# A change to a kernel

A Trainium2 kernel in Tile. Each change is traced through the code before it is run; then its result is given, and at the end why.

## The inputs

From the reference program:

~~~python
D_MODEL = 2048
BATCH = 1
SEQ = 256
DEPTH = 2
NORM_EPS = 1e-6
MLSTM_HEADS = 8
MLSTM_DQK = D_MODEL // 16
MLSTM_DV = D_MODEL // 8
MLSTM_CHUNK = 64
SSD_D_INNER = D_MODEL
SSD_HEADDIM = 64
SSD_HEADS = SSD_D_INNER // SSD_HEADDIM
SSD_STATE = 128
SSD_GROUPS = 8
SSD_CONV = 4
SSD_CHUNK = 128
ATTN_HEADS = 16
ATTN_HEAD_DIM = D_MODEL // ATTN_HEADS
MOBA_BLOCK = 256
MOBA_TOPK = 3
MOBA_Q_CHUNK = 16
ROPE_THETA = 10000.0
D_FF = (8 * D_MODEL + 3 * 256 - 1) // (3 * 256) * 256
MLSTM_QK_W = MLSTM_HEADS * MLSTM_DQK
MLSTM_V_W = MLSTM_HEADS * MLSTM_DV
SSD_BC_W = SSD_GROUPS * SSD_STATE
SSD_XBC_W = SSD_D_INNER + 2 * SSD_BC_W
IN_SPLITS = (MLSTM_QK_W, MLSTM_QK_W, MLSTM_V_W, MLSTM_V_W, MLSTM_HEADS, MLSTM_HEADS,
             SSD_D_INNER, SSD_XBC_W, SSD_HEADS)
IN_COLS = sum(IN_SPLITS)
MIX_W = MLSTM_V_W + SSD_D_INNER
kernel_name = 'hybrid_mlstm_ssd_moba_block'
~~~

The reference program's inputs, by name, type and shape:

~~~text
x: float32 [1, 256, 2048]
l0_norm_mix: float32 [2048]
l0_w_in: float32 [2048, 12336]
l0_mlstm_gate_bias: float32 [16]
l0_mlstm_norm: float32 [2048]
l0_ssd_conv_w: float32 [4, 4096]
l0_ssd_conv_b: float32 [4096]
l0_ssd_dt_bias: float32 [32]
l0_ssd_a_log: float32 [32]
l0_ssd_d: float32 [32]
l0_ssd_norm: float32 [2048]
l0_w_out: float32 [4096, 2048]
l0_norm_ffn: float32 [2048]
l0_ffn_gate: float32 [2048, 5632]
l0_ffn_up: float32 [2048, 5632]
l0_ffn_down: float32 [5632, 2048]
l1_norm_mix: float32 [2048]
l1_w_qkv: float32 [2048, 6144]
l1_w_o: float32 [2048, 2048]
l1_norm_ffn: float32 [2048]
l1_ffn_gate: float32 [2048, 5632]
l1_ffn_up: float32 [2048, 5632]
l1_ffn_down: float32 [5632, 2048]
final_norm: float32 [2048]
~~~

## The kernel

This version passes the check below. Parts that the changes do not touch are left out, as marked.

~~~python
from contextlib import ExitStack
import numpy as np
import concourse.bass as bass
import concourse.tile as tile
from concourse import mybir
from concourse._compat import with_exitstack
F32 = mybir.dt.float32
F32R = mybir.dt.float32r
AF = mybir.ActivationFunctionType
OP = mybir.AluOpType
AX = mybir.AxisListType
PSUM = bass.MemoryType.PSUM
DRAM = bass.MemoryType.DRAM
P = 128
T = 256
NT = T // P
D = 2048
KD = D // P
DFF = 5632
STRIP = 512
KC = 2
EPS = 1e-6
NEG = -1e30
MH, MDK, MDV = 8, 128, 256
SH, SHD, SG = 32, 64, 8
AH, AHD = 16, 128
C_Q, C_K, C_V, C_O, C_I, C_F, C_Z, C_X, C_B, C_C, C_DT = (
    0, 1024, 2048, 4096, 6144, 6152, 6160, 8208, 10256, 11280, 12304)
WARM = (8, 8)
SPACE = {"raw": 6, "sum": 2, "wh": 6, "wl": 6, "xa": 8, "sk": 3, "s": 9, "vh": 2}
PLAN = {
    "bc": "PPPPPPPP", "xz": "PPPPPPPP", "qk0": "PPPPPPPP", "w1": ("PSPSPSPP", "PSPSPSPP"),
    "v0": "PPPSPSPP", "o": "PPPSPSPP", "qk1": "PPPSPSPP", "v1": "PPPSPSPP", "w2": ("PPPSPSPP", "PPPSPSPP"),
    "x": "PSPSPSPP", "x0": "PPPSPSPP", "down4": ("PSPSPSPP", "PSPSPSPP"), "down3": ("PSPSPP", "PPPSPP"),
    "av0": "PPPSPSPP", "aq": "PPPSPSPP", "av1": "PPPSPSPP", "wo": ("PPPPPPPP", "PPPSPSPP"),
}
def _host_constants():
    idx = np.arange(P)
    ident = np.eye(P, dtype=np.float32)
    tri = np.where(idx[None, :] >= idx[:, None], 0.0, NEG).astype(np.float32)
    upto = np.ascontiguousarray(tri.T)
    mask_ls = np.concatenate([upto, np.zeros((P, P), np.float32), upto], axis=1)
    half = AHD // 2
    expo = -np.arange(half, dtype=np.float32) / np.float32(half)
    inv = np.power(10000.0, expo.astype(np.float64)).astype(np.float32)
    ang = (np.arange(T, dtype=np.float32)[:, None] * inv[None, :]).astype(np.float64)
    cos, sin = np.cos(ang).astype(np.float32), np.sin(ang).astype(np.float32)
    by_tok = np.stack([cos, -sin, sin], axis=1).reshape(NT, P, 3 * half)
    rope = np.ascontiguousarray(by_tok.transpose(1, 0, 2).reshape(P, NT * 3 * half))
    return {"ident": ident, "mask_sl": tri, "mask_ls": mask_ls, "rope": rope}
@with_exitstack
def hybrid_trunk(ctx: ExitStack, tc: tile.TileContext, a: dict, out: bass.AP):
    nc = tc.nc
    def pool(name, **kw):
        return ctx.enter_context(tc.tile_pool(name=name, bufs=1, **kw))
    pad = pool("pad")
    pad.tile([P, 32], F32, name="pad")
    big = pool("big")
    cst = pool("cst")
    sml = pool("sml")
    tmp = pool("tmp")
    psm = pool("psm", space=PSUM)
    drp = pool("drp", space=DRAM)
    x_in = a["x"][0]
    out2 = out[0]
    def home(tag):
        return lambda shape, name, dt=F32: big.tile(shape, dt, tag=tag, name=name, bufs=SPACE[tag])
    xa_home, sk_home, s_home, vh_home = home("xa"), home("sk"), home("s"), home("vh")
    def t2(shape, name, dt=F32):
        return tmp.tile(shape, dt, tag="tmp", name=name, bufs=9)
    def tiny(shape, tag):
        return sml.tile(shape, F32, tag=tag, name=tag, bufs=2)
    turn = [0]
    AUX = (6, 7, 4, 5)
    def bank(i, name):
        return psm.tile([P, 512], F32, tag=f"b{i}", name=name)
    def aux_bank(name):
        turn[0] += 1
        return bank(AUX[(turn[0] - 1) % len(AUX)], name)
    ones = cst.tile([P, P], F32, name="ones")
    nc.gpsimd.memset(ones, 1.0)
    xin = [big.tile([P, D], F32, tag="xr", name=f"xin{t}", bufs=2) for t in range(NT)]
    def load_x(lo, n):
        for t in range(NT):
            nc.sync.dma_start(xin[t][:, lo:lo + n], x_in[t * P:(t + 1) * P, lo:lo + n])
    load_x(0, T)
    rows = cst.tile([P, P], F32, name="rows")
    by_row = lambda nm: a[nm].rearrange("(a b) -> a b", b=P)
    nc.scalar.dma_start(rows[:16, :], by_row("l0_norm_mix"))
    def warm_up(n):
        b = aux_bank("warm")
        for _ in range(n):
            ins = nc.tensor.matmul(b[:, :P], ones, ones, start=True, stop=True).ins
        return ins
    ident = cst.tile([P, P], F32, name="ident")
    nc.scalar.dma_start(ident, a["ident"])
    pv = cst.tile([P, P], F32, name="pv")
    pr = aux_bank("p_rows")
    with tc.issue_after(warm_up(WARM[0])):
        rows_turned = nc.tensor.transpose(pr[:, :16], rows[:16, :], ident[:16, :16]).ins
    nc.vector.tensor_copy(pv[:, :16], pr[:, :16])
    G_MIX0, G_FFN0, G_MIX1, G_FFN1, G_ML, G_SS, G_CB = 0, 16, 32, 48, 64, 80, 96
    square = cst.tile([P, 1], F32, name="square")
    nc.scalar.activation(square, ones[:, :1], AF.Square)
    mhalf = cst.tile([P, 16], F32, name="mhalf")
    nc.gpsimd.memset(mhalf, -0.5)
    def rsqrt_mean(dst, src, n):
        m = tiny([P, 16], "rs")
        w = src.shape[-1]
        nc.vector.tensor_scalar(m[:, :w], src, 1.0 / n, EPS, op0=OP.mult, op1=OP.add)
        nc.gpsimd.tensor_tensor(dst, m[:, :w], mhalf[:, :w], op=OP.pow)
    def split(h, l, src, gain=None):
        if gain is None:
            nc.scalar.copy(h, src)
            nc.vector.tensor_sub(l, src, h.bitcast(F32))
        else:
            fresh[0] = nc.scalar.activation(h, src, AF.Copy, scale=gain).ins
            fresh[1] = nc.vector.scalar_tensor_tensor(l, src, gain, h.bitcast(F32), op0=OP.mult, op1=OP.subtract).ins
    last, cast, nth, fresh = [None], [None], [None], [None, None]
    clock = [0]
    held = [False]
    pending = []
    def later(wait, name, fn, *args):
        pending.append((clock[0] + wait, len(pending), name, fn, args))
    def run_until(keep):
        while pending:
            nxt = min(pending, key=lambda p: p[:2])
            if keep(nxt):
                break
            pending.remove(nxt)
            nxt[3](*nxt[4])
    def tick():
        clock[0] += 1
        run_until(lambda p: held[0] or p[0] > clock[0])
    def need(name):
        if any(q[2] == name for q in pending):
            assert not held[0], name
            run_until(lambda p: not any(q[2] == name for q in pending))
    class KT:
        def __init__(self, name, n, home, sums=None):
            self.name, self.pairs, self.home = name, [None] * (n // 2), home
            self.sums, self.sum_home = {}, sums or {}
        def pair(self, j):
            if self.pairs[j] is None:
                self.pairs[j] = self.home([P, 2, 2, T], f"{self.name}{j}", F32R)
            return self.pairs[j]
        def parts(self, k):
            need((self.name, k // 2))
            b = self.pair(k // 2)
            return b[:, k % 2, 0, :], b[:, k % 2, 1, :]
        def summed(self, j):
            need((self.name, j))
            if j not in self.sums:
                b = self.pair(j)
                xg = t2([P, 2, T], "xg")
                nc.vector.tensor_add(xg, b[:, :, 0, :].bitcast(F32), b[:, :, 1, :].bitcast(F32))
                self.sums[j] = activation_sums(xg, self.sum_home[j])
            return self.sums[j]
    def transpose_split(kt, j, src, gcol):
        b = kt.pair(j)
        pt = aux_bank("p_tr")
        for i in range(2):
            for t in range(NT):
                turned = nc.tensor.transpose(pt[:, i * T + t * P:i * T + (t + 1) * P], src[t][:, i * P:(i + 1) * P], ident)
        pair = pt.rearrange("p (a b) -> p a b", a=2)
        gains = None if gcol is None else [pv[:, gcol + 2 * j + i:gcol + 2 * j + i + 1] for i in range(2)]
        if j in kt.sums:
            xg = t2([P, 2, T], "xg")
            if gains is None:
                nc.scalar.copy(xg, pair)
            else:
                for i in range(2):
                    nc.scalar.activation(xg[:, i, :], pair[:, i, :], AF.Copy, scale=gains[i])
            split(b[:, :, 0, :], b[:, :, 1, :], xg)
            kt.sums[j] = activation_sums(xg, kt.sum_home[j])
        elif gains is None:
            split(b[:, :, 0, :], b[:, :, 1, :], pair)
        else:
            for i in range(2):
                split(b[:, i, 0, :], b[:, i, 1, :], pair[:, i, :], gains[i])
        return turned.ins
    def activation_sums(a, home):
        a11, a12, a21, a22 = a[:, 1, :P], a[:, 0, :P], a[:, 1, P:], a[:, 0, P:]
        sf = t2([P, 4, P], "sf")
        nc.vector.tensor_add(sf[:, 0, :], a21, a22)
        nc.vector.tensor_sub(sf[:, 2, :], a11, a21)
        nc.vector.tensor_sub(sf[:, 1, :], sf[:, 0, :], a11)
        nc.vector.tensor_sub(sf[:, 3, :], a12, sf[:, 1, :])
        sk = home([P, 4, 2, P], "sk", F32R)
        split(sk[:, :, 0, :], sk[:, :, 1, :], sf)
        return sk
    def turn_strip(kt, s, src, gcol, wait, step=0):
        for i in range(2):
            later(wait + i * step, (kt.name, 2 * s + i), transpose_split, kt, 2 * s + i,
                  [x[:, i * T:(i + 1) * T] for x in src], gcol)
    def weights(src, row, summed):
        raw = []
        for w, col in src:
            raw.append(home("raw")([P, 2, STRIP], "raw"))
            nc.sync.dma_start(raw[-1], w[row:row + 2 * P, col:col + STRIP].rearrange("(a p) f -> p a f", p=P))
        def parts(of, n=2):
            h = home("wh")([P, 2, STRIP], "wh", F32R)
            cast[0] = nc.scalar.copy(h[:, :n, :], of[:, :n, :]).ins
            return of, h, n
        def low(of, h, n):
            l = home("wl")([P, 2, STRIP], "wl", F32R)
            last[0] = nc.vector.tensor_sub(l[:, :n, :], of[:, :n, :], h[:, :n, :].bitcast(F32)).ins
            return [(h[:, i, :], l[:, i, :]) for i in range(n)]
        with tc.high_priority(offset=800), tc.issue_after(last[0]), tc.issue_after(cast[0]):
            if not summed:
                return [low(*parts(r)) for r in raw]
            a, b = raw
            sums = home("sum")([P, 2, STRIP], "sums")
            nc.vector.tensor_sub(sums[:, 0, :], b[:, 1, :], a[:, 1, :])
            pa = parts(a)
            nc.vector.tensor_sub(b[:, 1, :], b[:, 0, :], b[:, 1, :])
            pb = parts(b)
            nc.vector.tensor_sub(sums[:, 1, :], b[:, 0, :], sums[:, 0, :])
            b21, b11 = low(*pa)
            ps = parts(sums)
            nc.vector.tensor_sub(a[:, 0, :], a[:, 0, :], sums[:, 1, :])
            b22, t3 = low(*pb)
            pt = parts(a, 1)
            t1, t2_ = low(*ps)
            t4, = low(*pt)
            return b21, b11, b22, t3, t1, t2_, t4
    def block(src, kt, row, plan, after_sums=None, lead=1, ready=None, order=(0, 2, 1, 3)):
        n = len(plan)
        F = [None] * 4
        pre = None
        E = {}
        def add(dst, a, b, start, stop, **kw):
            (ah, al), (bh, bl) = a, b
            nc.tensor.matmul(dst, ah, bh, start=start, stop=False, **kw)
            nc.tensor.matmul(dst, ah, bl, start=False, stop=False, **kw)
            nth[0] = nc.tensor.matmul(dst, al, bh, start=False, stop=stop, **kw).ins
        first_s, last_s = plan.find("S"), plan.rfind("S")
        turn[0] = 0
        group = []
        for j in range(n):
            if plan[j] == "S":
                sk = kt.summed(j)
                held[0] = True
                b21, b11, b22, t3, t1, t2_, t4 = weights(src, row + 2 * j * P, True)
                tok = lambda k, t: tuple(x[:, t * P:(t + 1) * P] for x in kt.parts(k))
                k2, k1 = 2 * j, 2 * j + 1
                a11, a12, a22 = tok(k1, 0), tok(k2, 0), tok(k2, 1)
# ... lines 248 to 250 left out
                for p in (2, 1, 3, 7, 5, 6, 4):
                    if p in (2, 3, 4):
                        i = p - 2
                        fresh = F[i] is None
                        if fresh:
                            F[i] = bank(i, "acc_f")
                        add(F[i], *prod[p], start=fresh, stop=False)
                    else:
                        if p not in E:
                            E[p] = bank({1: 4, 7: 5, 5: 6, 6: 7}[p], "acc_e")
                        add(E[p], *prod[p], start=j == first_s, stop=j == last_s)
                if j == last_s:
                    pre = [t2([P, STRIP], "pre") for _ in range(4)]
                    p1, v, u3, w = pre
                    with tc.high_priority(offset=1600):
                        nc.scalar.copy(p1, E[1])
                        nc.vector.tensor_add(v, p1, E[6])
                        nc.vector.tensor_add(u3, v, E[7])
                        nc.vector.tensor_add(v, v, E[5])
                        nc.vector.tensor_add(w, u3, E[5])
                    if after_sums is not None:
                        after_sums(pre)
            else:
                group.append((j, weights(src, row + 2 * j * P, False)))
                if ready is not None:
                    ready(j, False)
                if len(group) < lead and j < n - 1 and n - j <= lead:
                    continue
                for i in order:
                    t, s = divmod(i, 2)
                    first = F[i] is None
                    if first:
                        F[i] = bank(i, "acc_f")
                    halves = (slice(0, T), slice(T, STRIP)) if lead > 1 and j == n - 1 and i == order[-1] else (slice(0, STRIP),)
                    for cs in halves:
                        for jj, w in group:
                            for kk in range(2):
                                xh, xl = kt.parts(2 * jj + kk)
                                ts = slice(t * P, (t + 1) * P)
                                add(F[i][:, cs], (xh[:, ts], xl[:, ts]), [v[:, cs] for v in w[s][kk]],
                                    start=first and jj == group[0][0] and kk == 0, stop=jj == n - 1 and kk == 1,
                                    skip_group_check=cs.start > 0)
                    if ready is not None and i == 1:
                        with tc.issue_after(nth[0]):
                            ready(j, True)
                group = []
            tick()
            if j == last_s:
                held[0] = False
        return F, pre
    def gathered(F, pre):
        for i in (0, 2, 1, 3):
            if pre is None:
                yield i // 2, i % 2, F[i]
            else:
                with tc.high_priority(offset=1600):
                    nc.vector.tensor_add(pre[i], pre[i], F[i])
                yield i // 2, i % 2, pre[i]
    def sumsq(acc, src):
        j = t2([P, src.shape[-1]], "sq")
        nc.scalar.activation(j, src, AF.Square, accum_out=acc)
    def norm_of(name, ss4):
        ss = tiny([P, NT], "ss")
        nc.vector.tensor_reduce(ss, ss4, axis=AX.X, op=OP.add)
        r = cst.tile([P, NT], F32, name="r" + name)
        rsqrt_mean(r, ss, D)
        return r
    w_in = a["l0_w_in"]
    xt0 = KT("xa", KD, xa_home, {j: s_home for j in range(KD // 2)})
    ss0 = cst.tile([P, NT, 4], F32, name="ss0")
    first_done = []
    def input_part(j):
        return transpose_split(xt0, j, [xin[t][:, j * T:(j + 1) * T] for t in range(NT)], G_MIX0)
    def input_ready(j, behind_products):
        if behind_products:
            if j < 7:
                with tc.high_priority(offset=1200):
                    input_part(j + 1)
            if j == 1:
                first_done.extend((cast[0], last[0], nth[0]))
        elif j == 0:
            load_x(T, T)
        elif j % 2 and j < 7:
            load_x((j + 1) * T, STRIP)
    def bc_block(s, ready=None):
        return block(((w_in, C_B + s * STRIP), (w_in, C_C + s * STRIP)), xt0, 0, PLAN["bc"], ready=ready)
    cb = {}
    bct = {}
    def conv_pair(dst, src, ch):
        pt = aux_bank("p_cv")
        for i in range(2):
            for t in range(NT):
                nc.tensor.transpose(pt[:, i * T + t * P:i * T + (t + 1) * P], src[t][:, i * P:(i + 1) * P], ident)
        cv = t2([P, 2, T], "cv")
        for i in range(2):
            ct = ch + i
            nc.scalar.activation(cv[:, i, :], pt[:, i * T:(i + 1) * T], AF.Identity, bias=convb[:, ct:ct + 1],
                                 scale=convw[:, 96 + ct:97 + ct])
        for i in range(2):
            ct = ch + i
            for tap in range(3):
                sh = 3 - tap
                nc.vector.scalar_tensor_tensor(cv[:, i, sh:], pt[:, i * T:(i + 1) * T - sh],
                                               convw[:, 32 * tap + ct:32 * tap + ct + 1], cv[:, i, sh:],
                                               op0=OP.mult, op1=OP.add)
        th = t2([P, 2, T], "thc")
        nc.scalar.activation(th, cv, AF.Tanh)
        nc.vector.scalar_tensor_tensor(dst, th, 1.0, cv, op0=OP.add, op1=OP.mult)
    def scaled(t, src, r):
        d = t2([P, STRIP], "tok")
        with tc.high_priority(offset=1600):
            nc.scalar.activation(d, src, AF.Copy, scale=r[:, t:t + 1])
        return d
    def bc_done(s, got):
        tok = {}
        for t, i, src in gathered(*got):
            tok[i, t] = scaled(t, src, r0_)
        for i, nm in enumerate("bc"):
            bct[s, i] = s_home([P, 4, T], f"{nm}T{s}")
            for j in range(2):
                later(1 + i, ("bc", s), conv_pair, bct[s, i][:, 2 * j:2 * j + 2, :],
                      [tok[i, t][:, j * T:(j + 1) * T] for t in range(NT)], 16 + 8 * i + 4 * s + 2 * j)
        for j in range(2):
            later(4 + j, "cb", cb_pair, s, j)
    def cb_pair(s, j):
        need(("bc", s))
        cb[2 * s + j] = s_home([P, 2, W3], "cb")
        for g in range(2):
            bT, cT = bct[s, 0][:, 2 * j + g, :], bct[s, 1][:, 2 * j + g, :]
            pcb = aux_bank("p_cb")
            nc.tensor.matmul(pcb[:, :T], bT[:, :P], cT, start=True, stop=True)
            nc.tensor.matmul(pcb[:, T:W3], bT[:, P:], cT[:, P:], start=True, stop=True)
            nc.scalar.copy(cb[2 * s + j][:, g, :], pcb[:, :W3])
    with tc.high_priority(offset=2000):
        with tc.issue_after(rows_turned):
            turned = input_part(0)
        cast[0], last[0] = fresh
        with tc.issue_after(turned):
            warm_up(WARM[1])
    FB = bc_block(0, input_ready)
    settled = ExitStack()
    for ins in first_done:
        settled.enter_context(tc.issue_after(ins))
    for c in range(4):
        for t in range(NT):
            sumsq(ss0[:, t, c:c + 1], xin[t][:, c * STRIP:(c + 1) * STRIP])
    r0_ = norm_of("0", ss0)
    pb = aux_bank("p_rb")
    for t in range(NT):
        dg = t2([P, P], "dg")
        nc.vector.tensor_scalar(dg, ident, r0_[:, t:t + 1], None, op0=OP.mult)
        nc.tensor.matmul(pb[:, t * P:(t + 1) * P], ones, dg, start=True, stop=True)
    rb0 = cst.tile([P, T], F32, name="rb0")
    nc.scalar.copy(rb0, pb[:, :T])
    rh0 = cst.tile([P, NT], F32, name="rh0")
    nc.vector.tensor_scalar(rh0, r0_, 0.5, None, op0=OP.mult)
    bc_done(0, FB)
    W3 = T + P
    mask_sl = cst.tile([P, P], F32, name="mask_sl")
    nc.gpsimd.dma_start(mask_sl, a["mask_sl"])
    r0 = 16
    for nm, n in (("l0_norm_ffn", 16), ("l1_norm_mix", 16), ("l1_norm_ffn", 16),
                  ("l0_mlstm_norm", 16), ("l0_ssd_norm", 16), ("l0_ssd_conv_b", 32)):
        nc.gpsimd.dma_start(rows[r0:r0 + n, :], by_row(nm))
        r0 += n
    pr = aux_bank("p_rows2")
    nc.tensor.transpose(pr[:, :P], rows, ident)
    nc.vector.tensor_copy(pv[:, 16:], pr[:, 16:P])
    gbias = cst.tile([96, 1], F32, name="gbias")
    alog = cst.tile([64, 1], F32, name="alog")
    nc.gpsimd.memset(gbias, 0.0)
    nc.gpsimd.memset(alog, 0.0)
    col1 = lambda v: v.rearrange("(a b) -> a b", b=1)
    nc.gpsimd.dma_start(gbias[0:8], col1(a["l0_mlstm_gate_bias"][8:16]))
    nc.gpsimd.dma_start(gbias[32:64], col1(a["l0_ssd_dt_bias"]))
    nc.gpsimd.dma_start(gbias[64:72], col1(a["l0_mlstm_gate_bias"][0:8]))
    nc.gpsimd.dma_start(alog[32:64], col1(a["l0_ssd_a_log"]))
    d_bc = cst.tile([P, SH], F32, name="d_bc")
    dsrc = a["l0_ssd_d"]
    nc.gpsimd.dma_start(d_bc, bass.AP(tensor=dsrc.tensor, offset=dsrc.offset, ap=[[0, P], [1, SH]]))
    cw_rows = t2([P, P], "cw_rows")
    nc.gpsimd.dma_start(cw_rows, a["l0_ssd_conv_w"].rearrange("j (c p) -> (j c) p", p=P))
    pcw = aux_bank("p_cw")
    nc.tensor.transpose(pcw[:, :P], cw_rows, ident)
    convw = cst.tile([P, P], F32, name="convw")
    nc.vector.tensor_scalar(convw, pcw[:, :P], 0.5, None, op0=OP.mult)
    convb = cst.tile([P, 32], F32, name="convb")
    nc.vector.tensor_scalar(convb, pv[:, G_CB:G_CB + 32], 0.5, None, op0=OP.mult)
    sgn = cst.tile([64, 1], F32, name="sgn")
    nc.gpsimd.memset(sgn[0:32], -1.0)
    nc.gpsimd.memset(sgn[32:64], 1.0)
    lam = cst.tile([64, 1], F32, name="lam")
    nc.scalar.activation(lam, alog, AF.Exp)
    nc.vector.tensor_scalar(lam, lam, -1.0, None, op0=OP.mult)
    wgp = []
    for half in range(2):
        wg = s_home([P, KD // 2, 96], "wg")
        nc.gpsimd.memset(wg, 0.0)
        for lo, c0, n in ((0, C_F, 8), (32, C_DT, 32), (64, C_I, 8)):
            nc.gpsimd.dma_start(wg[:, :, lo:lo + n],
                                w_in[half * D // 2:(half + 1) * D // 2, c0:c0 + n].rearrange("(a p) f -> p a f", p=P))
        wgh = s_home([P, KD // 2, 96], "wgh", F32R)
        wgl = s_home([P, KD // 2, 96], "wgl", F32R)
        split(wgh, wgl, wg)
        wgp.append((wgh, wgl))
    scr = drp.tile([SH + MH, T], F32, name="scr")
    cols = cst.tile([P, NT, P], F32, name="cols")
    ncols = cst.tile([P, NT, P], F32, name="ncols")
    colsrc = t2([P, T], "colsrc")
    CU, CCS, CDT, CEM = 0, 32, 64, 96
    def gate_chain():
        pg = aux_bank("p_gate")
        for k in range(KD):
            xh, xl = xt0.parts(k)
            wgh, wgl = wgp[k // 8]
            nc.tensor.matmul(pg[:96, :T], wgh[:, k % 8, :], xh, start=k == 0, stop=False)
            nc.tensor.matmul(pg[:96, :T], wgh[:, k % 8, :], xl, start=False, stop=False)
            nc.tensor.matmul(pg[:96, :T], wgl[:, k % 8, :], xh, start=False, stop=k == KD - 1)
        gate = t2([96, T], "gate")
        nc.vector.tensor_mul(gate, pg[:96, :T], rb0[:96])
        gv = t2([64, T], "gv")
        nc.vector.tensor_scalar(gv, gate[0:64], gbias[0:64], sgn, op0=OP.add, op1=OP.mult)
        u = t2([8, T], "u")
        nc.vector.tensor_scalar(u, gate[64:72], gbias[64:72], None, op0=OP.add)
        ab = t2([64, T], "ab")
        nc.vector.scalar_tensor_tensor(ab, gv, -1.0, gv, op0=OP.mult, op1=OP.max)
        nc.scalar.activation(ab, ab, AF.Exp, scale=-1.0)
        den = t2([64, T], "den")
        nc.vector.tensor_scalar(den, ab, 2.0, None, op0=OP.add)
        nc.vector.reciprocal(den, den)
        zz = sk_home([64, 4, T], "zz")
        z, z2, pp, sp = zz[:, 0, :], zz[:, 1, :], zz[:, 2, :], zz[:, 3, :]
        nc.vector.tensor_mul(z, ab, den)
        nc.vector.tensor_mul(z2, z, z)
        nc.vector.tensor_scalar(pp, z2, 1.0 / 17, None, op0=OP.mult)
        for n in (15, 13, 11, 9, 7, 5, 3):
            nc.vector.scalar_tensor_tensor(pp, pp, 1.0 / n, z2, op0=OP.add, op1=OP.mult)
        nc.vector.scalar_tensor_tensor(pp, pp, 1.0, z, op0=OP.add, op1=OP.mult)
        nc.vector.tensor_scalar(gv, gv, 0.0, None, op0=OP.max)
# ... lines 490 to 508 left out
    def gate_columns():
        pc = aux_bank("p_cols")
        for t in range(NT):
            nc.tensor.transpose(pc[:, t * P:(t + 1) * P], colsrc[:, t * P:(t + 1) * P], ident)
        nc.vector.tensor_copy(cols, pc[:, :T].rearrange("p (a b) -> p a b", a=NT))
        nc.vector.tensor_scalar(ncols, cols, -1.0, None, op0=OP.mult)
    settled.close()
    later(2, "gates", gate_chain)
    later(6, "gates", gate_columns)
    def decay_rows(first, home):
        need("gates")
        rb = home([P, 2, W3], "rows2")
        for lo, l0, n in ((0, 0, T), (T, P, P)):
            nc.gpsimd.dma_start(rb[:, :, lo:lo + n],
                                bass.AP(tensor=scr.tensor, offset=scr.offset + first * T + l0,
                                        ap=[[0, P], [T, 2], [1, n]]))
        for lo in (0, T):
            nc.vector.tensor_add(rb[:, :, lo:lo + P], rb[:, :, lo:lo + P],
                                 mask_sl[:, None, :].to_broadcast([P, 2, P]))
        return rb
    def decay(e, bias):
        nc.scalar.activation(e[:, :T], e[:, :T], AF.Exp, bias=bias[0])
        nc.scalar.activation(e[:, T:], e[:, T:], AF.Exp, bias=bias[1])
        return e
# ... lines 533 to 538 left out
        for t, i, src in gathered(*got):
# ... lines 540 to 552 left out
    def x_pair(s, j, tok, y):
        xs = t2([P, 2, T], "xs")
        conv_pair(xs, tok, 4 * s + 2 * j)
        px = aux_bank("p_xs")
        for t in range(NT):
            for i in range(2):
                nc.tensor.transpose(px[:, t * T + i * P:t * T + (i + 1) * P], xs[:, i, t * P:(t + 1) * P], ident)
        nc.scalar.copy(y[:, :, j * T:(j + 1) * T], px.rearrange("p (a b) -> p a b", a=NT))
    def ssd_decay(s, j, y, zg):
        need("cb")
        h0 = 8 * s + 2 * j
        es = decay_rows(MH + h0, s_home if j % 2 else sk_home)
        for hh in range(2):
            h = h0 + hh
            e = decay(es[:, hh, :], [ncols[:, t, CCS + h:CCS + h + 1] for t in range(NT)])
            for t, sl in ((0, slice(0, T)), (1, slice(T, W3))):
                nc.vector.scalar_tensor_tensor(e[:, sl], e[:, sl], cols[:, t, CDT + h:CDT + h + 1],
                                               cb[h // 8][:, (h // 4) % 2, sl], op0=OP.mult, op1=OP.mult)
        later(1, ("y", s), ssd_out, s, j, es, y, zg)
# ... lines 572 to 574 left out
        py = aux_bank("p_y")
# ... lines 576 to 591 left out
    def ssd_gate(s, g, y, zg):
        cs = slice(g * T, (g + 1) * T)
        nc.vector.tensor_mul(y[:, :, cs], y[:, :, cs], zg[:, :, cs])
        ssg = tiny([P, NT], "ssg")
        for t in range(NT):
            sumsq(ssg[:, t:t + 1], y[:, t, cs])
        rr = tiny([P, NT], "rrg")
        rsqrt_mean(rr, ssg, T)
        for t in range(NT):
            nc.scalar.activation(y[:, t, cs], y[:, t, cs], AF.Copy, scale=rr[:, t:t + 1])
        later(1, ("sx", 2 * s + g), transpose_split, sx, 2 * s + g, [y[:, t, cs] for t in range(NT)], G_SS)
# ... lines 603 to 605 left out
    def qk_done(g, got):
        tok = {}
        for t, i, src in gathered(*got):
# ... lines 609 to 613 left out
        for i in range(2):
            qk[g, i] = sk_home([P, 4, T], f"qk{i}")
            for j in range(2):
                later(1 + i, ("qk", g), qk_pair, qk[g, i][:, 2 * j:2 * j + 2, :],
                      [tok[i, t][:, j * T:(j + 1) * T] for t in range(NT)])
    def qk_pair(dst, src):
        pt = aux_bank("p_qt")
        for i in range(2):
            for t in range(NT):
                nc.tensor.transpose(pt[:, i * T + t * P:i * T + (t + 1) * P], src[t][:, i * P:(i + 1) * P], ident)
        nc.scalar.copy(dst, pt.rearrange("p (a b) -> p a b", a=2))
    mx = KT("mx", KD, s_home, {j: sk_home for j in range(KD // 2)})
    vh, em = {}, {}
    def qk_block(g, plan):
        qk_done(g, block(((w_in, C_Q + g * STRIP), (w_in, C_K + g * STRIP)), xt0, 0, plan))
    def v_block(g, plan, wait):
        for i in range(2):
            later(wait + i, ("e", g), mlstm_scores, g, i)
        got = block(((w_in, C_V + 2 * g * STRIP), (w_in, C_V + (2 * g + 1) * STRIP)), xt0, 0, plan)
        for i in range(2):
            vh[2 * g + i] = vh_home([P, NT, 2, MDV + 8], f"v{i}")[:, :, :, :MDV + 1]
            nc.gpsimd.memset(vh[2 * g + i][:, :, :, MDV:MDV + 1], 1.0)
        for t, i, src in gathered(*got):
            with tc.high_priority(offset=1600 if got[1] is None else 400):
                nc.scalar.activation(vh[2 * g + i][:, t, :, :MDV], src.rearrange("p (a b) -> p a b", a=2),
                                     AF.Copy, scale=r0_[:, t:t + 1])
    def mlstm_scores(g, i):
        need(("qk", g))
        es = decay_rows(4 * g + 2 * i, s_home)
        em[2 * g + i] = es
        for hh in range(2):
            h = 4 * g + 2 * i + hh
            e = decay(es[:, hh, :], [cols[:, t, CU + h:CU + h + 1] for t in range(NT)])
            qT, kT = qk[g, 0][:, 2 * i + hh, :], qk[g, 1][:, 2 * i + hh, :]
            ps = aux_bank("p_s")
            nc.tensor.matmul(ps[:, :T], kT[:, :P], qT, start=True, stop=True)
            nc.tensor.matmul(ps[:, T:W3], kT[:, P:], qT[:, P:], start=True, stop=True)
            nc.vector.scalar_tensor_tensor(e, ps[:, :W3], MDK ** -0.5, e, op0=OP.mult, op1=OP.mult)
# ... lines 652 to 664 left out
    def mlstm_norm(s):
# ... lines 666 to 680 left out
        for t in range(NT):
            for i in range(2):
                nc.scalar.activation(hm[:, t, i, :MDV], hm[:, t, i, :MDV], AF.Copy,
                                     scale=rr[:, 2 * t + i:2 * t + i + 1])
    def o_block(g, plan):
        for i in range(2):
            later(1 + i, ("hm", g), mlstm_out, 2 * g + i)
# ... lines 688 to 691 left out
        for t, i, src in gathered(*got):
# ... lines 693 to 699 left out
    xr_ = xin
    def project(w, row, kt, plans, done=None):
        for b in range(2):
            c0 = 2 * b * STRIP
            dst = [xr_[t][:, c0 + i * STRIP:c0 + (i + 1) * STRIP] for t in range(NT) for i in range(2)]
            got = block(((w, c0), (w, c0 + STRIP)), kt, row, plans[b])
            for t, i, src in gathered(*got):
                with tc.high_priority(offset=1600 if got[1] is None else 400):
                    nc.vector.tensor_add(dst[2 * t + i], dst[2 * t + i], src)
            if done is not None:
                for s in (2 * b, 2 * b + 1):
                    done(s)
    def next_x(name, gcol, sums, waits=(1, 2, 1, 2)):
        nx = KT("x" + name, KD, xa_home, sums)
        nx.sums = {j: None for j in sums}
        ss = cst.tile([P, NT, 4], F32, name="ss" + name)
        def done(s):
            cs = slice(s * STRIP, (s + 1) * STRIP)
            turn_strip(nx, s, [xr_[t][:, cs] for t in range(NT)], gcol, waits[s])
            for t in range(NT):
                sumsq(ss[:, t, s:s + 1], xr_[t][:, cs])
        return nx, ss, done
# ... lines 722 to 732 left out
    def ffn(xt, r, wg_, wu_, wd, name, finish, begin=None):
        def hidden(hT, i, s, plan):
            F, pre = block(((wg_, s * STRIP), (wu_, s * STRIP)), xt, 0, plan)
            got = {(t, i): src for t, i, src in gathered(F, pre)}
            hs = []
            for t in range(NT):
                g, u = got[t, 0], got[t, 1]
                h = t2([P, STRIP], "h")
                nc.scalar.activation(h, g, AF.Silu, scale=r[:, t:t + 1])
                nc.vector.scalar_tensor_tensor(h, u, r[:, t:t + 1], h, op0=OP.mult, op1=OP.mult)
                hs.append(h)
            turn_strip(hT, i, hs, None, 1)
        def down(hT, first, n, last):
            for q in range(2):
                c0 = 2 * q * STRIP
                dst = [xr_[t][:, c0 + n_ * STRIP:c0 + (n_ + 1) * STRIP] for t in range(NT) for n_ in range(2)]
                def add_all(what):
                    for d, x in zip(dst, what):
                        nc.vector.tensor_add(d, d, x)
                if last and begin is not None:
                    begin(2 * q)
                    begin(2 * q + 1)
                tail = last and q and name == "b"
                F, _ = block(((wd, c0), (wd, c0 + STRIP)), hT, first * STRIP, PLAN[f"down{n}"][q], add_all,
                             lead=2 if tail else 1, order=(0, 1, 2, 3) if tail else (0, 2, 1, 3))
                if tail:
                    finish_last(F)
                    continue
                with tc.high_priority(offset=1600):
                    add_all(F)
                if last:
                    for s in (2 * q, 2 * q + 1):
                        finish(s)
        first = 0
        for n in (4, 4, 3):
            over = s_home if n == 3 else sk_home
            hT = KT(f"h{name}{first}", 4 * n, s_home, {1: s_home, 3: over, 5: over})
            hT.sums = {j: None for j in range(2 * n) if "S" in [p[j] for p in PLAN[f"down{n}"]]}
            for i in range(n):
                hidden(hT, i, first + i, PLAN["x" if first + i else "x0"])
            down(hT, first, n, first + n == DFF // STRIP)
            first += n
    xt2, ss2, finish_ffn0 = next_x("2", G_MIX1, {1: sk_home, 3: sk_home, 5: sk_home})
    ffn(xt1, r1, a["l0_ffn_gate"], a["l0_ffn_up"], a["l0_ffn_down"], "a", finish_ffn0)
    HALF = AHD // 2
    rope = cst.tile([P, NT, 3, HALF], F32, name="rope")
    nc.gpsimd.tensor_copy(rope[:, 0, 0, 0:1], r1[:, 0:1])
    nc.scalar.dma_start(rope, a["rope"].rearrange("p (a b c) -> p a b c", a=NT, b=3))
    mask_ls = cst.tile([P, W3], F32, name="mask_ls")
# ... lines 782 to 788 left out
    scale = AHD ** -0.5
    parts = (slice(0, P), slice(P, W3))
    aq, av = {}, {}
    def rope_block(g, plan):
        F, pre = block(((w_qkv, g * STRIP), (w_qkv, D + g * STRIP)), xt2, 0, plan)
        tok = {}
        for t, i, src in gathered(F, pre):
# ... lines 796 to 810 left out
        for hh in range(4):
            later(3 + hh // 2, ("oh", g, hh // 2), attend, g, hh)
    def values(g, plan):
        F, pre = block(((w_qkv, 2 * D + 2 * g * STRIP), (w_qkv, 2 * D + (2 * g + 1) * STRIP)), xt2, 0, plan)
        for i in range(2):
            av[2 * g + i] = s_home([P, NT, STRIP], f"av{i}")
        for t, i, src in gathered(F, pre):
            with tc.high_priority(offset=1600 if pre is None else 400):
                nc.scalar.activation(av[2 * g + i][:, t, :], src, AF.Copy, scale=r2[:, t:t + 1])
    def attend(g, hh):
# ... lines 821 to 831 left out
        for i in range(2):
            nc.scalar.activation(pr_[:, parts[i]], pr_[:, parts[i]], AF.Exp, bias=mx_[:, i:i + 1], scale=scale,
                                 accum_out=mx_[:, 2 + i:3 + i])
        rs = tiny([P, 2], "rsx")
        nc.vector.reciprocal(rs, mx_[:, 2:4])
        for i in range(2):
            nc.scalar.activation(pr_[:, parts[i]], pr_[:, parts[i]], AF.Copy, scale=rs[:, i:i + 1])
        later(1, ("oh", g, hh // 2), attend_turn, g, hh, pr_)
    def attend_turn(g, hh, pr_):
        pt = aux_bank("p_pt")
        for j in range(3):
            nc.tensor.transpose(pt[:, j * P:(j + 1) * P], pr_[:, j * P:(j + 1) * P], ident)
        pT = t2([P, W3], "pT")
        nc.scalar.copy(pT, pt[:, :W3])
        later(1, ("o", 2 * g + hh // 2), attend_out, g, hh, pT)
    def attend_out(g, hh, pT):
        vv = av[g]
        po = aux_bank("p_o")
        hs = slice(hh * AHD, (hh + 1) * AHD)
        nc.tensor.matmul(po[:, :T], vv[:, 0, hs], pT[:, :T], start=True, stop=False)
        nc.tensor.matmul(po[:, P:T], vv[:, 1, hs], pT[:, T:], start=False, stop=True)
        ob = oT.pair(2 * g + hh // 2)
        split(ob[:, hh % 2, 0, :], ob[:, hh % 2, 1, :], po[:, :T])
    values(0, PLAN["av0"])
    rope_block(0, PLAN["aq"])
    rope_block(1, PLAN["aq"])
    values(1, PLAN["av1"])
    rope_block(2, PLAN["aq"])
    rope_block(3, PLAN["aq"])
    xt3, ss3, done3 = next_x("3", G_FFN1, {1: vh_home, 3: vh_home, 5: sk_home})
    project(a["l1_w_o"], 0, oT, PLAN["wo"], done3)
    r3 = norm_of("3", ss3)
    gain = {}
    def begin_ffn1(s):
        if s % 2 == 0:
            gain["pair"] = sk_home([P, 2, STRIP], "gf")
        gain[s] = gain["pair"][:, s % 2, :]
        fsrc = a["final_norm"]
        nc.scalar.dma_start(gain[s], bass.AP(tensor=fsrc.tensor, offset=fsrc.offset + s * STRIP, ap=[[0, P], [1, STRIP]]))
    ssf = [cst.tile([P, 5], F32, name=f"ssf{t}") for t in range(NT)]
    def finish_ffn1(s):
        cs = slice(s * STRIP, (s + 1) * STRIP)
        for t in range(NT):
            sumsq(ssf[t][:, s:s + 1], xr_[t][:, cs])
            nc.vector.tensor_mul(xr_[t][:, cs], xr_[t][:, cs], gain[s])
    def finish_last(F):
        for t in range(NT):
            for s in (2, 3):
                lo, f = s * STRIP, F[2 * t + s - 2]
                whole = t == 0 or s == 2
                for n, (cs, fs) in enumerate([(slice(lo, lo + STRIP), slice(0, STRIP))] if whole else
                                             [(slice(lo + i * T, lo + (i + 1) * T), slice(i * T, (i + 1) * T)) for i in range(2)]):
                    with tc.high_priority(offset=1600):
                        nc.vector.tensor_add(xr_[t][:, cs], xr_[t][:, cs], f[:, fs])
                    sumsq(ssf[t][:, s + n:s + n + 1], xr_[t][:, cs])
            ss = tiny([P, 1], "ss_f")
            nc.vector.tensor_reduce(ss, ssf[t][:, :4 + t], axis=AX.X, op=OP.add)
            rf = tiny([P, 1], "rf")
            rsqrt_mean(rf, ss, D)
            for c in range(4):
                cs = slice(c * STRIP, (c + 1) * STRIP)
                if c > 1:
                    nc.vector.scalar_tensor_tensor(xr_[t][:, cs], xr_[t][:, cs], rf, gain[c], op0=OP.mult, op1=OP.mult)
                else:
                    nc.scalar.activation(xr_[t][:, cs], xr_[t][:, cs], AF.Copy, scale=rf)
                (nc.sync if t else nc.scalar).dma_start(out2[t * P:(t + 1) * P, cs], xr_[t][:, cs])
    ffn(xt3, r3, a["l1_ffn_gate"], a["l1_ffn_up"], a["l1_ffn_down"], "b", finish_ffn1, begin_ffn1)
_INS = ['x', 'l0_norm_mix', 'l0_w_in', 'l0_mlstm_gate_bias', 'l0_mlstm_norm', 'l0_ssd_conv_w', 'l0_ssd_conv_b',
        'l0_ssd_dt_bias', 'l0_ssd_a_log', 'l0_ssd_d', 'l0_ssd_norm', 'l0_w_out', 'l0_norm_ffn', 'l0_ffn_gate',
        'l0_ffn_up', 'l0_ffn_down', 'l1_norm_mix', 'l1_w_qkv', 'l1_w_o', 'l1_norm_ffn', 'l1_ffn_gate', 'l1_ffn_up',
        'l1_ffn_down', 'final_norm']
_CONSTS = _host_constants()
def kernel(**inputs):
    import concourse.bacc as bacc
    from concourse.bass_utils import run_bass_kernel_spmd
    nc = bacc.Bacc("TRN2", target_bir_lowering=False, num_devices=1, dynamic_dma_scratch_size=8192)
    arrays, args = {}, {}
    for name, v in [(n, inputs[n]) for n in _INS] + list(_CONSTS.items()):
        v = np.ascontiguousarray(v)
        arrays[f"in_{name}"] = v
        args[name] = nc.dram_tensor(f"in_{name}", v.shape, mybir.dt.from_np(v.dtype), kind="ExternalInput").ap()
    out = nc.dram_tensor("out_0", (1, T, D), F32, kind="ExternalOutput").ap()
    with tile.TileContext(nc) as tc:
        hybrid_trunk(tc, args, out)
    r = run_bass_kernel_spmd(nc, [arrays], core_ids=[0])
    return r.results[0]["out_0"]
~~~

## The check

Each version is built for the chip and then run in the instruction-level simulator with its race detector on. The run must end, and the outputs must be finite and agree with the reference within bounds. A version can fail by a data race, a semaphore race, a deadlock, NaN or inf, wrong values, a read of memory that it has not written, or a refusal by the build. The simulator fills memory that was never written with NaN and refuses most reads of bytes that still belong to an earlier tile. Tile gives a tile its slot at its first write; tiles of one tag take their slots in the order in which the code first writes them, while other ready work may be reordered; a deadlock over slots is found when the kernel is built.

## Change 1, to the kernel above

~~~diff
--- before.py
+++ after.py
@@ -26,7 +26,7 @@
 AH, AHD = 16, 128
 C_Q, C_K, C_V, C_O, C_I, C_F, C_Z, C_X, C_B, C_C, C_DT = (
     0, 1024, 2048, 4096, 6144, 6152, 6160, 8208, 10256, 11280, 12304)
-WARM = (8, 8)
+WARM = (7, 8)
 SPACE = {"raw": 6, "sum": 2, "wh": 6, "wl": 6, "xa": 8, "sk": 3, "s": 9, "vh": 2}
 PLAN = {
     "bc": "PPPPPPPP", "xz": "PPPPPPPP", "qk0": "PPPPPPPP", "w1": ("PSPSPSPP", "PSPSPSPP"),
@@ -86,14 +86,14 @@
     load_x(0, T)
     rows = cst.tile([P, P], F32, name="rows")
     by_row = lambda nm: a[nm].rearrange("(a b) -> a b", b=P)
+    ident = cst.tile([P, P], F32, name="ident")
+    nc.scalar.dma_start(ident, a["ident"])
     nc.scalar.dma_start(rows[:16, :], by_row("l0_norm_mix"))
     def warm_up(n):
         b = aux_bank("warm")
         for _ in range(n):
             ins = nc.tensor.matmul(b[:, :P], ones, ones, start=True, stop=True).ins
         return ins
-    ident = cst.tile([P, P], F32, name="ident")
-    nc.scalar.dma_start(ident, a["ident"])
     pv = cst.tile([P, P], F32, name="pv")
     pr = aux_bank("p_rows")
     with tc.issue_after(warm_up(WARM[0])):
@@ -111,8 +111,8 @@
         nc.gpsimd.tensor_tensor(dst, m[:, :w], mhalf[:, :w], op=OP.pow)
     def split(h, l, src, gain=None):
         if gain is None:
-            nc.scalar.copy(h, src)
-            nc.vector.tensor_sub(l, src, h.bitcast(F32))
+            fresh[0] = nc.scalar.copy(h, src).ins
+            fresh[1] = nc.vector.tensor_sub(l, src, h.bitcast(F32)).ins
         else:
             fresh[0] = nc.scalar.activation(h, src, AF.Copy, scale=gain).ins
             fresh[1] = nc.vector.scalar_tensor_tensor(l, src, gain, h.bitcast(F32), op0=OP.mult, op1=OP.subtract).ins
@@ -224,7 +224,8 @@
             t1, t2_ = low(*ps)
             t4, = low(*pt)
             return b21, b11, b22, t3, t1, t2_, t4
-    def block(src, kt, row, plan, after_sums=None, lead=1, ready=None, order=(0, 2, 1, 3)):
+    def block(src, kt, row, plan, after_sums=None, lead=1, ready=None, order=(0, 2, 1, 3),
+              first_weights=None):
         n = len(plan)
         F = [None] * 4
         pre = None
@@ -271,7 +272,7 @@
                     if after_sums is not None:
                         after_sums(pre)
             else:
-                group.append((j, weights(src, row + 2 * j * P, False)))
+                group.append((j, first_weights if j == 0 and first_weights else weights(src, row + 2 * j * P, False)))
                 if ready is not None:
                     ready(j, False)
                 if len(group) < lead and j < n - 1 and n - j <= lead:
@@ -283,13 +284,17 @@
                         F[i] = bank(i, "acc_f")
                     halves = (slice(0, T), slice(T, STRIP)) if lead > 1 and j == n - 1 and i == order[-1] else (slice(0, STRIP),)
                     for cs in halves:
+                        apart = cs.start > 0
+                        if apart:
+                            F.append(bank(4, "acc_last"))
+                        dst = F[4][:, :T] if apart else F[i][:, cs]
                         for jj, w in group:
                             for kk in range(2):
                                 xh, xl = kt.parts(2 * jj + kk)
                                 ts = slice(t * P, (t + 1) * P)
-                                add(F[i][:, cs], (xh[:, ts], xl[:, ts]), [v[:, cs] for v in w[s][kk]],
-                                    start=first and jj == group[0][0] and kk == 0, stop=jj == n - 1 and kk == 1,
-                                    skip_group_check=cs.start > 0)
+                                add(dst, (xh[:, ts], xl[:, ts]), [v[:, cs] for v in w[s][kk]],
+                                    start=(first or apart) and jj == group[0][0] and kk == 0,
+                                    stop=jj == n - 1 and kk == 1)
                     if ready is not None and i == 1:
                         with tc.issue_after(nth[0]):
                             ready(j, True)
@@ -318,22 +323,62 @@
     w_in = a["l0_w_in"]
     xt0 = KT("xa", KD, xa_home, {j: s_home for j in range(KD // 2)})
     ss0 = cst.tile([P, NT, 4], F32, name="ss0")
-    first_done = []
-    def input_part(j):
+    marks = {}
+    def behind(j):
+        stack = ExitStack()
+        for ins in marks[j]:
+            stack.enter_context(tc.issue_after(ins))
+        return stack
+    def input_turn(j):
         return transpose_split(xt0, j, [xin[t][:, j * T:(j + 1) * T] for t in range(NT)], G_MIX0)
     def input_ready(j, behind_products):
         if behind_products:
             if j < 7:
                 with tc.high_priority(offset=1200):
-                    input_part(j + 1)
-            if j == 1:
-                first_done.extend((cast[0], last[0], nth[0]))
+                    input_turn(j + 1)
+            marks[j] = cast[0], last[0], nth[0]
         elif j == 0:
             load_x(T, T)
-        elif j % 2 and j < 7:
-            load_x((j + 1) * T, STRIP)
-    def bc_block(s, ready=None):
-        return block(((w_in, C_B + s * STRIP), (w_in, C_C + s * STRIP)), xt0, 0, PLAN["bc"], ready=ready)
+        elif j in (1, 4, 5):
+            load_x((1, None, None, 2, 3)[j - 1] * STRIP, STRIP)
+    def first_pair(src, turns_after, warm):
+        raw = []
+        for w, col in src:
+            raw.append(home("raw")([P, 2, STRIP], "raw"))
+            nc.sync.dma_start(raw[-1], w[:2 * P, col:col + STRIP].rearrange("(a p) f -> p a f", p=P))
+        b = xt0.pair(0)
+        pt = aux_bank("p_tr")
+        with tc.issue_after(turns_after):
+            for i in range(2):
+                for t in range(NT):
+                    turned = nc.tensor.transpose(pt[:, i * T + t * P:i * T + (t + 1) * P],
+                                                 xin[t][:, i * P:(i + 1) * P], ident).ins
+        with tc.issue_after(turned):
+            warm_up(warm)
+        pair = pt.rearrange("p (a b) -> p a b", a=2)
+        high = [home("wh")([P, 2, STRIP], "wh", F32R) for _ in raw]
+        low = [home("wl")([P, 2, STRIP], "wl", F32R) for _ in raw]
+        def tied():
+            stack = ExitStack()
+            for ins in (last[0], cast[0]):
+                stack.enter_context(tc.issue_after(ins))
+            return stack
+        def staged(s, k):
+            with tied():
+                split(high[s][:, k, :], low[s][:, k, :], raw[s][:, k, :])
+            cast[0], last[0] = fresh
+        for k in range(2):
+            g = pv[:, G_MIX0 + k:G_MIX0 + k + 1]
+            with tied() if k else ExitStack():
+                split(b[:, k, 0, :], b[:, k, 1, :], pair[:, k, :], g)
+            cast[0], last[0] = fresh
+            staged(0, k)
+        for k in range(2):
+            staged(1, k)
+        return [[(h[:, k, :], l[:, k, :]) for k in range(2)] for h, l in zip(high, low)]
+    def bc_block(s, ready=None, first=None):
+        return block(((w_in, C_B + s * STRIP), (w_in, C_C + s * STRIP)), xt0, 0, PLAN["bc"], ready=ready,
+                     first_weights=first)
     cb = {}
     bct = {}
     def conv_pair(dst, src, ch):
@@ -382,18 +427,14 @@
             nc.tensor.matmul(pcb[:, T:W3], bT[:, P:], cT[:, P:], start=True, stop=True)
             nc.scalar.copy(cb[2 * s + j][:, g, :], pcb[:, :W3])
     with tc.high_priority(offset=2000):
-        with tc.issue_after(rows_turned):
-            turned = input_part(0)
-        cast[0], last[0] = fresh
-        with tc.issue_after(turned):
-            warm_up(WARM[1])
-    FB = bc_block(0, input_ready)
-    settled = ExitStack()
-    for ins in first_done:
-        settled.enter_context(tc.issue_after(ins))
+        first = first_pair(((w_in, C_B), (w_in, C_C)), rows_turned, WARM[1])
+    FB = bc_block(0, input_ready, first)
     for c in range(4):
-        for t in range(NT):
-            sumsq(ss0[:, t, c:c + 1], xin[t][:, c * STRIP:(c + 1) * STRIP])
+        with behind((2, 3, 5, 6)[c]):
+            for t in range(NT):
+                sumsq(ss0[:, t, c:c + 1], xin[t][:, c * STRIP:(c + 1) * STRIP])
+    settled = behind(6)
+    settled.__enter__()
     r0_ = norm_of("0", ss0)
     pb = aux_bank("p_rb")
     for t in range(NT):
@@ -407,6 +448,7 @@
     bc_done(0, FB)
     W3 = T + P
     mask_sl = cst.tile([P, P], F32, name="mask_sl")
+    nc.gpsimd.tensor_copy(mask_sl[:, :1], xin[NT - 1][:, 2 * STRIP:2 * STRIP + 1])
     nc.gpsimd.dma_start(mask_sl, a["mask_sl"])
     r0 = 16
     for nm, n in (("l0_norm_ffn", 16), ("l1_norm_mix", 16), ("l1_norm_ffn", 16),
@@ -446,6 +488,7 @@
     for half in range(2):
         wg = s_home([P, KD // 2, 96], "wg")
         nc.gpsimd.memset(wg, 0.0)
+        nc.gpsimd.tensor_copy(wg[:, 0, 95:], xin[NT - 1][:, 2 * STRIP:2 * STRIP + 1])
         for lo, c0, n in ((0, C_F, 8), (32, C_DT, 32), (64, C_I, 8)):
             nc.gpsimd.dma_start(wg[:, :, lo:lo + n],
                                 w_in[half * D // 2:(half + 1) * D // 2, c0:c0 + n].rearrange("(a p) f -> p a f", p=P))
@@ -868,6 +911,9 @@
         gain[s] = gain["pair"][:, s % 2, :]
         fsrc = a["final_norm"]
         nc.scalar.dma_start(gain[s], bass.AP(tensor=fsrc.tensor, offset=fsrc.offset + s * STRIP, ap=[[0, P], [1, STRIP]]))
+    def gain_at(cs):
+        lo = cs.start % STRIP
+        return gain[cs.start // STRIP][:, lo:lo + cs.stop - cs.start]
     ssf = [cst.tile([P, 5], F32, name=f"ssf{t}") for t in range(NT)]
     def finish_ffn1(s):
         cs = slice(s * STRIP, (s + 1) * STRIP)
@@ -875,26 +921,37 @@
             sumsq(ssf[t][:, s:s + 1], xr_[t][:, cs])
             nc.vector.tensor_mul(xr_[t][:, cs], xr_[t][:, cs], gain[s])
     def finish_last(F):
+        pieces = {0: [(2 * STRIP, F[0]), (3 * STRIP, F[1])],
+                  1: [(2 * STRIP, F[2]), (3 * STRIP, F[3]), (3 * STRIP + T, F[4][:, :T])]}
         for t in range(NT):
-            for s in (2, 3):
-                lo, f = s * STRIP, F[2 * t + s - 2]
-                whole = t == 0 or s == 2
-                for n, (cs, fs) in enumerate([(slice(lo, lo + STRIP), slice(0, STRIP))] if whole else
-                                             [(slice(lo + i * T, lo + (i + 1) * T), slice(i * T, (i + 1) * T)) for i in range(2)]):
-                    with tc.high_priority(offset=1600):
-                        nc.vector.tensor_add(xr_[t][:, cs], xr_[t][:, cs], f[:, fs])
-                    sumsq(ssf[t][:, s + n:s + n + 1], xr_[t][:, cs])
-            ss = tiny([P, 1], "ss_f")
-            nc.vector.tensor_reduce(ss, ssf[t][:, :4 + t], axis=AX.X, op=OP.add)
+            x = xr_[t]
+            done = 2
+            for n, (lo, f) in enumerate(pieces[t]):
+                w = f.shape[-1]
+                with tc.high_priority(offset=1600):
+                    nc.vector.tensor_add(x[:, lo:lo + w], x[:, lo:lo + w], f)
+                if t == 0 or n != 1:
+                    cs = slice(lo, lo + w)
+                else:
+                    cs = slice(lo, lo + T)
+                if n == len(pieces[t]) - 1:
+                    so_far = tiny([P, 1], "so_far")
+                    nc.vector.tensor_reduce(so_far, ssf[t][:, :done], axis=AX.X, op=OP.add)
+                    nc.vector.tensor_scalar(so_far, so_far, 1.0 / D, EPS, op0=OP.mult, op1=OP.add)
+                sumsq(ssf[t][:, done:done + 1], x[:, cs])
+                nc.vector.tensor_mul(x[:, cs], x[:, cs], gain_at(cs))
+                done += 1
             rf = tiny([P, 1], "rf")
-            rsqrt_mean(rf, ss, D)
-            for c in range(4):
-                cs = slice(c * STRIP, (c + 1) * STRIP)
-                if c > 1:
-                    nc.vector.scalar_tensor_tensor(xr_[t][:, cs], xr_[t][:, cs], rf, gain[c], op0=OP.mult, op1=OP.mult)
+            with tc.high_priority(offset=1600):
+                nc.vector.scalar_tensor_tensor(rf, ssf[t][:, done - 1:done], 1.0 / D, so_far, op0=OP.mult, op1=OP.add)
+                nc.gpsimd.tensor_tensor(rf, rf, mhalf[:, :1], op=OP.pow)
+            c1, c2 = 640, 1344
+            for cs in (slice(c1, c2), slice(0, c1), slice(c2, D)):
+                if cs.start == 0:
+                    nc.scalar.activation(x[:, cs], x[:, cs], AF.Copy, scale=rf)
                 else:
-                    nc.scalar.activation(xr_[t][:, cs], xr_[t][:, cs], AF.Copy, scale=rf)
-                (nc.sync if t else nc.scalar).dma_start(out2[t * P:(t + 1) * P, cs], xr_[t][:, cs])
+                    nc.vector.tensor_scalar(x[:, cs], x[:, cs], rf, None, op0=OP.mult)
+                (nc.scalar if t and cs.start == 0 else nc.sync).dma_start(out2[t * P:(t + 1) * P, cs], x[:, cs])
     ffn(xt3, r3, a["l1_ffn_gate"], a["l1_ffn_up"], a["l1_ffn_down"], "b", finish_ffn1, begin_ffn1)
 _INS = ['x', 'l0_norm_mix', 'l0_w_in', 'l0_mlstm_gate_bias', 'l0_mlstm_norm', 'l0_ssd_conv_w', 'l0_ssd_conv_b',
         'l0_ssd_dt_bias', 'l0_ssd_a_log', 'l0_ssd_d', 'l0_ssd_norm', 'l0_w_out', 'l0_norm_ffn', 'l0_ffn_gate',
~~~

### Trace

1. The hunks in order.
 - `WARM = (7, 8)`: one warm-up matmul fewer.
 - The `ident` tile and its DMA move ahead of the `rows[:16, :]` DMA on the scalar queue.
 - `split` without gain stores its two instructions in `fresh`.
 - `block` takes `first_weights`, used at j == 0. The last half of accumulator 3 goes to `bank(4, "acc_last")` (tag b4), appended as F[4]; `skip_group_check` is gone.
 - `input_part` becomes `input_turn`. `marks[j]` replaces `first_done`. The `load_x` schedule for `xin` changes from odd j to `j in (1, 4, 5)`.
 - New `first_pair`: 2 "raw", 2 "wh" and 2 "wl" tiles, `xt0.pair(0)`, one aux bank for `p_tr` and one more through `warm_up`.
 - `sumsq` of the input sits behind `marks` 2, 3, 5, 6, and `settled` is `behind(6)`.
 - `gpsimd.tensor_copy` from `xin[1][:, 1024:1025]` goes into `mask_sl[:, :1]` and into `wg[:, 0, 95:]`.
 - `gain_at`, and a rewritten `finish_last` with tiny tags "so_far" and "rf".

2. `WARM` and the `ident` move. `warm_up(7)` writes bank tile "warm" with start and stop on each matmul, and its last `ins` still exists. `ident` is read by the transpose `pr[:, :16]`, which comes after both DMAs in the code, so Tile orders it. Closed.

3. `split` and `fresh`. `fresh` is a list of two, defined before any call. `cast[0], last[0] = fresh` gives the ScalarE instruction to `cast` and the VectorE one to `last`, as `weights` uses them. Closed.

4. `first_pair`. Does every operand have a writer? `raw[0]` and `raw[1]` are each filled whole by one sync DMA (rows 0 to 255, both k). The transposes read `xin[t][:, 0:256]`, written by `load_x(0, T)`. `pv` columns 0 and 1 come from `tensor_copy(pv[:, :16], pr[:, :16])`.
 `b[:, k, 0, :]` and `b[:, k, 1, :]` are written for k = 0 and 1, so pair 0 is complete. `high[s][:, k, :]` and `low[s][:, k, :]` are written for all four (s, k), and the result has the form w[s][kk] = (h, l) that `add` reads.
 The first writes of "wh" run high[0], high[1], as allocated, and likewise "wl". Two tiles of six per tag are taken, so no slot wait arises here. `tied()` at k = 1 refers to instructions already traced. `with tied() if k else ExitStack()` parses as a conditional expression. Closed.

5. `first_weights` in `block`. At j = 0 the expression takes the tuple and calls no `weights`, whose row 0 loads are those of `first_pair`. `ready(0, False)` is still called. Closed.

6. The load schedule. Question: is each 256-column piece of `xin` loaded before the turn that reads it? Per trip j the order in `block` is: `ready(j, False)`, then products, then at i == 1 `ready(j, True)`. With lead=1, `len(group) < lead` is never true, so every j reaches i == 1. `ready(j, True)` runs `input_turn(j + 1)`, which reads `xin[t][:, (j+1)*256:(j+2)*256]`.
 - j = 0: `load_x(T, T)` writes 256 to 511; the turn of 1 reads 256 to 511. Good.
 - j = 1: index 0 of the tuple gives 1, so `load_x(512, 512)` writes 512 to 1023; the turn of 2 reads 512 to 767. Good.
 - j = 2: no load; the turn of 3 reads 768 to 1023. Good.
 - j = 3: 3 is not in (1, 4, 5), so no load; the turn of 4 reads 1024 to 1279.
 - j = 4: index 3 gives 2, so `load_x(1024, 512)` writes 1024 to 1535; the turn of 5 reads 1280 to 1535.
 - j = 5: index 4 gives 3, so 1536 to 2047 is written; the turn of 6 reads 1536 to 1791.
 The trip j = 3 reads 1024 to 1279 one trip before the only load that covers it.

7. Could anything else write those columns first? The `xin` writers before `project` are `load_x(0, T)`, `load_x(T, T)` and the three strip loads. The tiles come from tag "xr" with 2 buffers, and `xin` is their first use. Before the change, `elif j % 2 and j < 7` loaded (3+1)*256 = 1024 at j = 3, exactly ahead of that turn.

8. Could scheduling rescue the order? Tile derives dependencies from code order. The transposes for `input_turn(4)` are traced before the DMA, so the DMA gets a write-after-read edge and must wait for them; it cannot go first. The high priority of 1200 pulls the turn earlier, if anything. So on every schedule the TensorE transposes read 128 by 256 float32 values of both `xin` tiles that nothing has written. This fault stands.

9. `marks`. `ready(j, True)` runs for j = 0 to 7, so keys 2, 3, 5 and 6 exist before `behind` reads them. Chunk 2 of `sumsq` (1024 to 1535) follows the load in code order. Closed.

10. The gpsimd copies. `mask_sl[:, :1]` is overwritten by the full DMA after it. `wg[:, 0, 95:]` keeps an x value in column 95, outside 0:8, 32:64 and 64:72; it lands in row 95 of `pg`. The printed uses of `gate` are rows 0:64 and 64:72, so row 95 stays unused there; `gate_chain` is partly left out. Both operands are in SBUF, legal for GpSimd.

11. `acc_last`. The tail plan is "PPPSPP": at j = 5, group = {4, 5}, i = 3 splits. F[3][:, :256] takes the first half. The apart half starts at jj == 4, kk == 0 with `start=True` in bank 4, whose earlier holder E[1] is read at j = 3 into `pre`, so its release precedes. By the Trainium skill's PSUM page, `first_mm` clears bits over that bank alone, so F[3] keeps its sums. F[3][:, 256:] holds trips 0 to 2, F[4] trips 4 and 5, and `add_all(pre)` the S trip: each part is added once.

12. `finish_last`. For t = 1, columns 2, 3 and 4 of `ssf` are written in turn; `so_far` reduces :4 and the last column enters through `rf`. For t = 0 it reduces :3 and column 3 enters. EPS is added once. Each gain multiply follows its sum of squares, and the spans 640:1344, 0:640 and 1344:2048 cover 2048. Closed.

13. Weighing. The one fault is step 6, and it is certain on every schedule. The bytes are never written at that point, so the transpose takes unwritten memory; NaN in the outputs would be the consequence of the same read. The forecast is a failure by reading unwritten memory, with NaN as the other possible face of it.

Verdict before the run: it reads memory that it has not written, or goes out of bounds (chance of passing: 3 in 100).

### Result

The version produced NaN or inf.

~~~text
NonfiniteError: p_tr_303 has 32768 nan elements, 100%
~~~

## Trying a fix

Step 6 found it: trip j = 3 calls `input_turn(4)` before j = 4 loads `xin` columns 1024 to 1279. The message's 32768 elements are 128 by 256, one `pair[:, i, :]` of a `p_tr` tile, all NaN. Strip 2 must load at j = 3.

~~~diff
--- before.py
+++ after.py
@@ -340,6 +340,6 @@
         elif j == 0:
             load_x(T, T)
-        elif j in (1, 4, 5):
-            load_x((1, None, None, 2, 3)[j - 1] * STRIP, STRIP)
+        elif j in (1, 3, 5):
+            load_x((1, None, 2, None, 3)[j - 1] * STRIP, STRIP)
     def first_pair(src, turns_after, warm):
         raw = []
~~~

Strips 1, 2 and 3 now load at trips 1, 3 and 5, ahead of the turns of pieces 2, 4 and 6, so every transpose has a writer. No tile or slot count changes. The remaining risk is a second fault hidden behind the NaN: `acc_last` in bank 4, the second half of F[3] that gets no `stop` of its own, or the left-out lines that read `gate`. These look sound, so a pass is likely. Chance of passing: 88 in 100.

The patched version passed the check.

The pass confirms that loading strip 2 at j = 3 ends the NaN; it tests no other hunk alone, and the patched version was not run on a chip. The patch cures the fault and gives up the change's regrouped loads: strips 1, 2 and 3 load at 1, 3 and 5 as before the change. "Strip 2 must load at j = 3" is too narrow: j = 2, for one, also precedes `input_turn(4)`.

## Why change 1 failed

Tile derives a wait from code order, so a read gets one only on writers traced before it. A load traced after the reader waits for the reader instead and cannot supply its data. By the rule of the check, memory never written holds NaN.

Before the change, `elif j % 2 and j < 7` tied each strip to the trip whose turn first reads it.

By the code a chip would be harmed too (not run): whatever bytes lay in SBUF would enter pair 4 of `xt0`, which the layer-0 projections read.

The trace in hindsight. The cause forecast was right; the message shows it as NaN. Step 6 decided it, by walking the trips, and step 8 rightly shows that the order cannot be rescued.

Step 13 looked for NaN in the outputs; the NaN was reported earlier, in a `p_tr` tile, and the message says nothing of the outputs. It also expected a failure for reading unwritten memory, where the message reports non-finite values.

Step 5 says that the expression "takes the tuple"; `first_pair` returns a list, which changes nothing in the result. Step 10 leaned on the partly left-out `gate_chain` and said so. The patched version keeps the `first_pair`, `acc_last` and `finish_last` code and both Pool copies, so its pass settles those doubts for the simulator. No second fault showed.

To carry over. When a change regroups loads issued from inside a loop, tabulate for each trip the columns loaded so far against the columns that the same trip's compute reads; a load traced after its reader cannot feed it.
